# A change to a kernel

A Trainium2 kernel in raw Bass. Each change is traced through the code before it is run; then its result is given, and at the end why.

## The inputs

From the reference program:

~~~python
D_MODEL = 1024
BATCH = 1
SEQ = 1024
DEPTH = 1
D_MIX = D_MODEL
SSM_WIDTH = D_MIX // 2
SSM_GROUP = 16
SSM_GROUPS = SSM_WIDTH // SSM_GROUP
SSM_STATE = 64
MLA_HEADS = 4
QK_NOPE = 128
QK_ROPE = 64
QK_DIM = QK_NOPE + QK_ROPE
V_HEAD = 128
MLA_WIDTH = MLA_HEADS * V_HEAD
Q_LORA = 256
KV_LORA = 128
PLE_DIM = 256
ROPE_THETA = 10000.0
Q_BLOCK = 128
LN_EPS = 1e-5
RMS_EPS = 1e-6
DT_MIN = 1e-3
DT_MAX = 1e-1
MAX_POS_OFFSET = 4096
DEEPNORM_ALPHA = (2 * DEPTH) ** 0.25
DEEPNORM_BETA = (8 * DEPTH) ** -0.25
IN_SPLITS = (SSM_WIDTH, SSM_WIDTH, Q_LORA, KV_LORA, QK_ROPE, MLA_WIDTH)
D_IN = sum(IN_SPLITS)
IN_SPLIT_POINTS = tuple(int(v) for v in np.cumsum(IN_SPLITS)[:-1])
GRID_W = 64
HEAD_DIM = 64
N_HEADS_DIL = 8
N_HEADS_NA = 8
WIDTH_DIL = N_HEADS_DIL * HEAD_DIM
WIDTH_NA = N_HEADS_NA * HEAD_DIM
DIL_PATTERNS = ((128, 1), (512, 4), (2048, 16))
QUERY_BLOCK = 64
NA_ROWS_MAX = 8
NA_COLS = 16
T5_BUCKETS = 32
T5_MAX_DISTANCE = 1024
D_FF = 2816
CONV_WIDTH = 3
def setup_inputs(seed=0):
    out = dict(first_inputs(seed))
    for name, value in second_inputs(seed + 1).items():
        if name != "x":
            out[name + "_2"] = value
    return out
def setup_inputs(seed=0):
    import zlib
    import numpy as np
    out = dict(_drawn_inputs(seed))
    spreads = {}
    factors = {'a_re': 64.0,
     'a_im': 64.0,
     'log_dt': 64.0,
     'b_re': 64.0,
     'b_im': 64.0,
     'c_re': 64.0,
     'c_im': 64.0,
     'b_glu': 8.0,
     'q_norm_g': 8.0,
     'kv_norm_g': 8.0,
     'g_mix_2': 8.0,
     'g_ffn_2': 3.758,
     'conv_b_2': 8.0,
     'g_final_2': 2.704}
    for name, (base, spread) in spreads.items():
        noise = np.random.default_rng([zlib.crc32(name.encode()), seed]).standard_normal(out[name].shape)
        drawn = base * np.exp(spread * noise) if base else spread * noise
        out[name] = __import__('jax').numpy.asarray(drawn.astype(out[name].dtype))
    for name, factor in factors.items():
        out[name] = (out[name] * factor).astype(out[name].dtype)
    return out
~~~

## The kernel

This version passes the check below. Parts that the changes do not touch are left out, as marked.

~~~python
import math
from contextlib import ExitStack
import numpy as np
import concourse.bass as bass
from concourse import mybir
F32 = mybir.dt.float32
I32 = mybir.dt.int32
F32R = mybir.dt.float32r
ALU = mybir.AluOpType
ACT = mybir.ActivationFunctionType
P = 128
SEQ = 1024
D = 1024
FT = D // P
BANK = 512
PAGE = 1024
RING = 4
PAGES, FRONT = 50, 12
# ... lines 19 to 28 left out
N_UP = 22
# ... lines 30 to 43 left out
def program(nc, t, out):
    with ExitStack() as ctx:
        sems = {}
        def S(name):
            if name not in sems:
                sems[name] = ctx.enter_context(nc.semaphore(name))
            return sems[name]
        front = ctx.enter_context(nc.sbuf_tensor("front", [P, FRONT * PAGE], F32))
        back = ctx.enter_context(nc.sbuf_tensor("back", [P, (PAGES - FRONT) * PAGE], F32))
# ... lines 53 to 60 left out
        ps = ctx.enter_context(nc.psum_tensor("ps", [P, 8, BANK], F32))
        def sb(name, cols, dt=F32):
            return ctx.enter_context(nc.sbuf_tensor(f"sb_{name}", [P, cols], dt))
# ... lines 64 to 71 left out
        ones = sb("ones", P)
        rope_c = sb("rope_c", 2)
        eps = sb("eps", 2)
        csilu = sb("csilu", 8)
# ... lines 76 to 82 left out
        ada_raw = sb("ada_raw", 48)
# ... lines 84 to 90 left out
        ring = pages(0, RING)
# ... lines 92 to 129 left out
        DTAB = [32 * PAGE, 12 * PAGE + 19 * BANK]
# ... lines 131 to 139 left out
        VTR = pages(16, 4)
# ... lines 141 to 163 left out
        ACT_STEP = {"c_ready": 1, "dt_ready": 2, "mag_ready": 3, "sin_ready": 5, "rope_sin": 7}
# ... lines 165 to 177 left out
        def attention_pe(pe, A, bufs, items, per_turn, turns):
            SBUF, PTB = bufs
            n, step, used = len(items), 0, 0
# ... lines 181 to 223 left out
        def attention_dve(dve, A, bufs, items, per_turn, turns, scale, before):
            SBUF, PTB = bufs
            n, step, used = len(items), 0, 0
# ... lines 227 to 320 left out
        def dl_pe(pe):
            for u in range(DL_UNITS + DL_OUT):
                if u < DL_UNITS:
# ... lines 324 to 331 left out
                    for r in range(4):
                        for i in range(2):
                            h = slice(64 * i, 64 * i + 64)
                            at = b * P + 32 * r
# ... lines 336 to 340 left out
                if 0 <= t < DL_UNITS:
                    pe.wait_ge(S("dil_norm"), t + 1)
                    for i in range(2):
                        if t >= 1:
                            pe.wait_ge(S("dil_pt_dve" if i else "dil_pt_act"), t)
                        for j in range(4):
                            at = BANK * i + j * P
# ... lines 348 to 350 left out
                if 0 <= o < DL_UNITS:
# ... lines 352 to 357 left out
                    for j in range(2):
                        for i in range(2):
                            at = (2 * hp + i) * HD
# ... lines 361 to 363 left out
                    if o % 4 == 3:
                        for r in range(4):
                            for j in range(2):
                                for i in range(2):
                                    at = (2 * hp + i) * HD
# ... lines 369 to 440 left out
        def na_pe(pe):
            for u in range(NA_UNITS + OUT_LAG):
# ... lines 443 to 453 left out
                if 0 <= t < NA_UNITS:
                    n = na_unit(t)[3]
                    pe.wait_ge(S("na_norm"), t + 1)
                    for i in range(2):
                        if t >= 1:
                            pe.wait_ge(S("na_pt_dve" if i else "na_pt_act"), t)
                        for j in range(n):
                            at = 384 * i + j * P
# ... lines 462 to 464 left out
                if 0 <= o < NA_UNITS:
# ... lines 466 to 470 left out
                    for j in range(n):
                        for i in range(2):
                            at = (2 * hp + i) * HD
# ... lines 474 to 553 left out
        def tiles_to(N, k):
            names = list(NORMS)
            return sum(NORMS[x] for x in names[:names.index(N)]) + k
# ... lines 557 to 568 left out
        def spread_tiles(pe, x):
            for j in range(4):
                at = slice(32 * j, 32 * j + 32)
                mm = pe.matmul(ps[:, 4 + j, 0:256], pick[at, :], x[at, :], start=True, stop=True)
            return mm
        def norm_pe(pe, N, kts, src, ones_, centered, T, ready=None, parts=FT):
# ... lines 575 to 605 left out
        def norm_act(act, N, kts, src, dst, gain, bias, epscol, centered, T, then=None):
# ... lines 607 to 647 left out
        B_WOUT = 39
        B_WPG = B_WOUT + 16
        B_V1 = B_WPG + 16
        B_QK1 = B_V1 + 4
        B_V2 = B_QK1 + 16
        B_QK2 = B_V2 + 4
# ... lines 654 to 660 left out
        def nth(b):
            return KINDS[:b - B_V1].count(KINDS[b - B_V1])
        @block.sync
        def _(sp):
# ... lines 665 to 685 left out
            def with_ada(base, w, m0, ada0, its):
                with sp.Fori(0, its) as i:
                    blocks_ = []
                    for j in range(4):
                        blocks_ += [tile_of(w, i * 4 + (m0 + j)), tile_of(t["w_ada"], i * 4 + (ada0 + j))]
                    loads(base, i * 8 + base, blocks_)
# ... lines 692 to 715 left out
            def dist_tables(hp):
                for i in range(2):
                    at, a = (2 * hp + i) * 1024, DTAB[hp % 2] + 864 * i
# ... lines 719 to 749 left out
            stage(B_DOWN + 20, 2, 1, lambda i: [tile_of(t["w_down"], 20 + j) for j in range(2)])
            for k in range(FT):
# ... lines 752 to 760 stand in the diff
                pool.dma_start(TM[s * GC:(s + 1) * GC, :, s * GC:P], GSB[0:GC, :, 0:P - s * GC])\
                    .then_inc(S("tm_landed"), 16)
            pool.wait_ge(S("dve_step"), DVE_STEP["tables_built"])
            pool.wait_ge(S("x_in_dram"), 16)
            for s in range(STEP):
# ... lines 766 to 773 stand in the diff
                               UU[s * GC:(s + 1) * GC, :, :]).then_inc(S("y_in_dram"), 16)
            pool.wait_ge(S("y_in_dram"), 16 * STEP)
# ... lines 776 to 778 left out
            pool.wait_ge(S("norm_ready"), tiles_to("q_norm", 2))
# ... lines 780 to 784 left out
            def split(b, i=0, per=0):
                n, more = nth(b), KINDS[b - B_V1:b - B_V1 + per].count("split")
                pool.wait_ge(S(f"w_landed{b % RING}"), i * (16 * per // RING) + 16 * (b // RING + 1))
                if (n >= 2 or per) and b < B_DOWN + 2:
                    pool.wait_ge(S("w_used"), i * more + (B_V1 + n - 1))
                elif b >= B_DOWN + 2:
                    pool.wait_ge(S("down_used"), 2 * (b - B_DOWN) - 2)
                raw = ring[:, b % RING, :]
                pool.tensor_tensor(WR[n % 2], raw, zero[:, 0:1].to_broadcast((P, PAGE)), ALU.add)\
                    .then_inc(S("w_high"), 1)
                pool.wait_ge(S("w_high"), i * more + (n + 1))
                pool.tensor_tensor(WR[2 + n % 2], raw, WR[n % 2].bitcast(F32),
                                   ALU.subtract).then_inc(S("w_split"), 1)
            def split_stage(b0, per, its):
                kinds = KINDS[b0 - B_V1:b0 - B_V1 + per]
                for j in range(per):
                    if kinds[j] == "split":
                        split(b0 + j)
                if its > 1:
                    with pool.Fori(1, its) as i:
                        for j in range(per):
                            if kinds[j] == "split":
                                split(b0 + j, i, per)
# ... lines 808 to 811 left out
            pool.wait_ge(S("relb_ones"), 2)
            pool.dma_start(relb[0:32, :], t["rel_bias"]).then_inc(S("relb_landed"), 16)
# ... lines 814 to 828 stand in the diff
            split_stage(B_WOUT2, 4, 2)
            split_stage(B_UP, 4, N_UP // 2)
            for b in range(B_DOWN, B_DOWN + N_UP):
                split(b)
        @block.scalar
        def _(act):
# ... lines 835 to 845 left out
            act.activation(csilu[:], VV("c"), ACT.Silu).then_inc(S("act_step"), 1)
            act.wait_ge(S("ssm_landed"), 16)
            act.activation(sm(3), sm(2), ACT.Exp).then_inc(S("act_step"), 1)
            act.wait_ge(S("dve_step"), DVE_STEP["dt_are"])
            act.activation(sm(6), sm(4), ACT.Exp).then_inc(S("act_step"), 1)
            act.wait_ge(S("dve_step"), DVE_STEP["theta_reduced"])
            act.activation(sm(7), sm(5), ACT.Sin).then_inc(S("act_step"), 1)
            act.activation(sm(8), sm(5), ACT.Sin, scale=0.5).then_inc(S("act_step"), 1)
            act.wait_ge(S("eps_set"), 2)
            norm_act(act, "ln_emb", FT, lambda k: XN[:, k, :], lambda k: XN[:, k, :],
                     lambda k: V("ln_emb_g", k), lambda k: V("ln_emb_b", k), 0, True, TEMPS_1)
            def z(tile, dst, func):
                act.wait_ge(S("z_tile"), tile + 1)
                src = two(2 * (tile % 2))
                if tile < 4:
# ... lines 861 to 881 stand in the diff
                               ps[:, 5 + x % 2, :], ACT.Copy).then_inc(S("ssm_ps_read"), 1)
            for x in range(8, 16):
                r, odd = (x - 8) // 2, x % 2
                act.wait_ge(S("ssm_ps"), x + 1)
                act.activation(GSB[0:GC, 8 * r + odd:8 * r + 8:2, :],
                               ps[0:GC, 5 + x % 2, :].rearrange("p (g n) -> p g n", g=4), ACT.Copy)\
# ... lines 888 to 894 stand in the diff
                act.wait_ge(S("ssm_ps"), x + 1)
                act.activation(SS[:, i, 4 * q4:4 * q4 + 4, :].rearrange("p q n -> p (q n)"),
                               ps[:, 5 + x % 2, :], ACT.Copy).then_inc(S("ssm_ps_read"), 1)
# ... lines 898 to 904 stand in the diff
            for x in range(24, 32):
                r, odd = (x - 24) // 2, x % 2
                act.wait_ge(S("ssm_ps"), x + 1)
                act.activation(UU[:, 8 * r + odd:8 * r + 8:2, :],
                               ps[:, 5 + x % 2, :].rearrange("p (g n) -> p g n", g=4), ACT.Copy)\
# ... lines 910 to 915 left out
            for m in range(4):
                act.wait_ge(S("kv_tile"), m + 1)
                act.activation(KN[:, m, :], two(2 * (m % 2)), ACT.Copy).then_inc(S("kv_free"), 1)
            for kt in range(8):
                act.wait_ge(S("kv_tile"), 4 + kt + 1)
                act.activation(VT[:, kt, :], ps[:, kt % 4, :], ACT.Copy).then_inc(S("kv_free"), 1)
            for m in range(4):
                act.wait_ge(S("q_tile"), m + 1)
                act.activation(QN[:, m, :], two(2 * (m % 2)), ACT.Copy).then_inc(S("q_free"), 1)
# ... lines 925 to 933 left out
            attention_act(act, "mla", BUFS_1, mla_items()[0], MLA_SCALE)
# ... lines 935 to 950 stand in the diff
                act.wait_ge(S(ready), count)
                act.activation(HH[k], src[:, k, :], ACT.Copy).then_inc(S("h_high"), 1)
            act.wait_ge(S("gains_made"), 1)
            act.wait_ge(S("norm_ready"), tiles_to("ln_1", FT))
            act.dma_start(x_spill, X2).then_inc(S("x2_spilled"), 16)
            norm_act(act, "rms_mix", FT, lambda k: X2[:, k, :], lambda k: HV[:, k, :],
                     lambda k: gains[:, k:k + 1], lambda k: ada[:, k:k + 1], 1, False, TEMPS_3,
                     lambda k: high(k, "norm_ready", tiles_to("rms_mix", k + 1), HV))
# ... lines 959 to 963 left out
            act.activation(near[:, 191:256], ps[0:HEADS2, 5, 447:512], ACT.Copy).then_inc(S("dist_free"), 1)
            act.activation(near[:, 256:320], ps[0:HEADS2, 6, 0:64], ACT.Copy).then_inc(S("dist_free"), 1)
            act.activation(every4.rearrange("p (b x) -> p b x", b=4)[:, 0], far[:, 0], ACT.Copy).then_inc(S("dist_free"), 1)
            act.activation(every4[:, 128:239], far[:, 1, 0:111], ACT.Copy).then_inc(S("dist_free"), 1)
            act.activation(every4[:, 272:384], far[:, 2, 16:128], ACT.Copy).then_inc(S("dist_free"), 1)
# ... lines 969 to 975 stand in the diff
                    if m < 4 and A == "na":
                        act.activation(QN2[:, m, :].rearrange("p (m r c) -> p m r c", m=8, c=8), by_tile(src),
                                       ACT.Copy, scale=HD ** -0.5).then_inc(S("na_qk_free"), 1)
                    elif m < 4:
                        act.activation(DQ[:, m, :].rearrange("p (b r j) -> p b r j", b=8, r=4),
                                       src.rearrange("p (b j r) -> p b r j", b=8, r=4),
                                       ACT.Copy, scale=HD ** -0.5).then_inc(S("dil_qk_free"), 1)
# ... lines 983 to 1000 stand in the diff
                    for half in range(2):
                        act.wait_ge(S("gate_tile"), i * 8 + (2 * j + half + 1))
                        if not (isinstance(i, int) and i == 0 and j < 2):
# ... lines 1004 to 1020 left out
                     lambda k: high(k, "norm_ready", tiles_to("rms_ffn", k + 1), HV2))
            def up_body(i):
                for j in range(2):
                    for half in range(2):
# ... lines 1025 to 1028 left out
                        act.activation(UPB[:, 2 * j + half, :], two(4 * j + 2 * half), ACT.Identity,
                                       scale=one(conv, n + (2 + half) * N_UP),
# ... lines 1031 to 1053 left out
        def _(dve):
# ... lines 1055 to 1223 left out
            dve.wait_ge(S("norm_ready"), tiles_to("q_norm", 2))
# ... lines 1225 to 1251 left out
            for i in range(2):
                for j in range(4):
                    m = 4 * i + j
                    dve.wait_ge(S("wo_tile"), m + 1)
                    dve.scalar_tensor_tensor(XN[:, m, :], XN[:, m, :], ALPHA, two(2 * (m % 2)),
                                             ALU.mult, ALU.add).then_inc(S("u_ready"), 1)
            for i in range(2):
                for j in range(4):
                    m = 4 * i + j
                    dve.wait_ge(S("pg_free"), m + 1)
                    tt(page(24 + m % 2), page(24 + m % 2), PP[:, m, :], ALU.mult)
                    dve.tensor_tensor(X2[:, m, :], XN[:, m, :], page(24 + m % 2), ALU.add)\
                        .then_inc(S("ple_ready"), 1)
                    dve.wait_ge(S("ple_ready"), m + 1)
                    if m:
                        if m > 1:
                            dve.wait_ge(S("tile_added"), m - 1)
# ... lines 1269 to 1275 stand in the diff
            norm_dve(dve, "rms_mix", FT, lambda k: X2[:, k, :], lambda k: HV[:, k, :], False, TEMPS_3)
            def low(base, src):
                for k in range(FT):
                    dve.wait_ge(S("h_high"), base + k + 1)
# ... lines 1280 to 1282 left out
            dve.wait_ge(S("norm_scaled"), tiles_to("rms_mix", FT))
# ... lines 1284 to 1294 left out
                    .then_inc(S("na_v_dve"), 1)
            for m in range(8):
# ... lines 1297 to 1303 stand in the diff
            def merge_body(i):
                for j in range(4):
# ... lines 1306 to 1311 left out
                    dve.tensor_tensor(pg(MRG, i * 4 + j), a, b, ALU.add).then_inc(S("gate_used"), 1)
# ... lines 1313 to 1317 left out
            for m in range(FT):
                dve.wait_ge(S("wo2_tile"), m + 1)
                dve.scalar_tensor_tensor(X3[:, m, :], two(2 * (m % 2)), ada[:, 16 + m:17 + m], X3[:, m, :],
                                         ALU.mult, ALU.add).then_inc(S("x3_ready"), 1)
# ... lines 1322 to 1343 left out
            for kk in range(2 * N_UP + 1):
                if kk in (N_UP + 1, 2 * N_UP):
# ... lines 1346 to 1348 left out
                    for j in range(4):
                        x = X4[:, 4 * g + j, :]
                        dve.scalar_tensor_tensor(x, two(2 * j), ada[:, 40 + 4 * g + j:41 + 4 * g + j], x,
                                                 ALU.mult, ALU.add).then_inc(S("x4_ready"), 1)
# ... lines 1353 to 1360 left out
            norm_dve(dve, "final", FT, lambda k: X4[:, k, :], lambda k: X4[:, k, :], False, TEMPS_4)
        @block.tensor
# ... lines 1363 to 1372 stand in the diff
                                       start=start and k == 0, stop=stop and k == kts - 1)
# ... lines 1374 to 1403 stand in the diff
                if x >= 2:
# ... lines 1405 to 1410 left out
            for x in range(8, 16):
# ... lines 1412 to 1414 left out
                for j in range(4):
                    q = 4 * r + j
                    for i in range(2):
# ... lines 1418 to 1424 stand in the diff
                q4, i = (x - 16) // 2, x % 2
                for j in range(4):
                    q = 4 * q4 + j
                    for g2 in range(2):
                        mm = pe.matmul(ps[64 * g2:64 * g2 + 64, 5 + x % 2, j * P:(j + 1) * P],
# ... lines 1430 to 1436 stand in the diff
                pe.wait_ge(S("ssm_ps_read"), x - 1)
                r, odd = (x - 24) // 2, x % 2
                h = slice(64 * odd, 64 * odd + 64)
                for j in range(4):
# ... lines 1441 to 1443 left out
                    for i in range(2):
# ... lines 1445 to 1451 stand in the diff
            norm_pe(pe, "q_norm", 2, None, ones_q[:], False, TEMPS_2)
            pe.wait_ge(S("norm_ready"), tiles_to("kv_norm", 1))
            b = B_UKV
            block_landed(B_UKV)
            for m in range(4):
                if m >= 2:
                    pe.wait_ge(S("kv_free"), m - 1)
                tile(2 * (m % 2), b % RING, lambda k: CKV, kts=1, at=m * P).then_inc(S("kv_tile"), 1)
            for kt in range(8):
# ... lines 1461 to 1464 left out
                mm = pe.matmul(ps[:, kt % 4, :], CKV[:, kt * P:(kt + 1) * P], ring[:, b % RING, BANK:2 * BANK],
                               start=True, stop=True).then_inc(S("kv_tile"), 1)
            pe.wait_ge(S("kv_tile"), 12)
            pe.sem_inc(S("w_used"), 1)
            pe.wait_ge(S("norm_ready"), tiles_to("q_norm", 2))
# ... lines 1470 to 1477 left out
            pe.sem_inc(S("w_used"), 1)
# ... lines 1479 to 1487 left out
            pe.sem_inc(S("w_used"), 1)
            pe.wait_ge(S("yg_ready"), 4)
            pe.wait_ge(S("qr_free"), 2)
            for m in range(4):
# ... lines 1492 to 1494 left out
                mm = tile(2 * (m % 2), (B_GLU + m // 2) % RING, lambda k: YF[:, k, :], kts=4,
                          at=(m % 2) * P, step=2 * P)
                mm.then_inc(S("glu_tile"), 1)
                if m % 2:
                    pe.wait_ge(S("glu_tile"), m + 1)
                    pe.sem_inc(S("w_used"), 1)
# ... lines 1501 to 1505 left out
            for m in range(8):
                block_landed(B_PP + m // 4)
                if m >= 2:
                    pe.wait_ge(S("pp_free"), m - 1)
                mm = tile(2 * (m % 2), (B_PP + m // 4) % RING, lambda k: PT_IN[:, k, :], kts=2,
                          at=(m % 4) * P, step=BANK)
                mm.then_inc(S("pp_tile"), 1)
                if m % 4 == 3:
                    pe.wait_ge(S("pp_tile"), m + 1)
# ... lines 1515 to 1526 stand in the diff
            pe.wait_ge(S("norm_scaled"), tiles_to("rms_mix", FT))
            pe.wait_ge(S("relb_landed"), 16)
            pe.wait_ge(S("onehot_landed"), 16)
            for x in range(4):
                mm = pe.matmul(ps[0:HEADS2, 4 + x, :], relb[0:33, :], page(20, 2)[0:33, x * BANK:(x + 1) * BANK],
# ... lines 1532 to 1539 stand in the diff
                        for nt in range(2):
                            mm = pe.matmul(ps[:, bank + nt, :], WR[slot + w_][:, k * P:(k + 1) * P],
                                           x_[k][:, nt * BANK:(nt + 1) * BANK],
                                           start=k == 0 and n == 0, stop=k == FT - 1 and n == 2)
                            if give_back and k == 0 and n == 0 and nt == 0:
                                mm.then_inc(S(give_back), 1)
                return mm
            def values_turned(A, s):
                if A == "na":
                    src, bank = lambda j: VTR[:, j, s * P:(s + 1) * P], 5 + s % 2
                else:
                    bank = 5 + s % 3
# ... lines 1552 to 1554 left out
                        first = P * (s - 7) - 64 if s < 15 else (0, 1, 6, 7)[s - 15] * P
                        src = lambda j: DVT[:, j, first:first + P]
# ... lines 1557 to 1588 stand in the diff
                    pe.wait_ge(S("w_split"), n + 1)
                    for k in range(2):
                        if A == "dil":
                            pe.wait_ge(S("h_split"), 2 * b + k + 1)
                        for j in range(4):
                            for m, (w_, x_) in enumerate(((0, HH), (0, HL), (2, HH))):
                                for nt in range(2):
                                    at = k * BANK + j * P
                                    mm = pe.matmul(ps[:, 2 * j + nt, :], WR[n % 2 + w_][:, at:at + P],
# ... lines 1598 to 1600 left out
                                    if b > 0 and k == 0 and j == 0 and m == 0 and nt == 0:
                                        mm.then_inc(S("w_used"), 1)
                            if b == 3 and k == 1:
                                mm.then_inc(S(f"{A}_v_tiles"), 1)
# ... lines 1605 to 1622 stand in the diff
            def turns_of(b, i, per):
                return i * (per // RING) + b // RING
            def merge_body(i):
                first = isinstance(i, int) and i == 0
                for j in range(4):
                    for half in range(2):
                        n = nth(B_MERGE + 3 * j + half)
# ... lines 1630 to 1632 left out
                        back = "w_used" if half else None if first and j == 0 else "raw_used"
                        tile3(2 * half, n % 2, back).then_inc(S("gate_tile"), 1)
                    b = B_MERGE + 3 * j + 2
                    block_landed(b, turns_of(b, i, 12))
                    if not (first and j == 0):
                        pe.wait_ge(S("branch_read"), i * 8 + 2 * j)
                    tile(4, b % RING, lambda k: OAT[:, k, :], kts=4, give_back=True)
                    tile(6, b % RING, lambda k: ONT[:, k, :], kts=4, at=4 * P).then_inc(S("branch_tile"), 1)
# ... lines 1641 to 1644 left out
            pe.sem_inc(S("raw_used"), 1)
# ... lines 1646 to 1655 left out
                    tile3(2 * (j % 2), n % 2, None if start else "w_used", FT if start else None)\
# ... lines 1657 to 1661 left out
            pe.sem_inc(S("w_used"), 1)
# ... lines 1663 to 1673 left out
                        tile3(4 * j + 2 * half, n % 2, None if start else "w_used", 2 * FT if start else None)\
# ... lines 1675 to 1679 left out
            pe.sem_inc(S("w_used"), 1)
            pe.wait_ge(S("ffn_ready"), N_UP)
            for kk in range(2 * N_UP):
# ... lines 1683 to 1686 left out
                for m in range(4):
                    if k == 0 and g == 1:
                        pe.wait_ge(S("x4_ready"), m + 1)
                    for q, (w_, x_) in enumerate(((0, 0), (0, 2), (2, 0))):
                        for nt in range(2):
                            at = kk % 2 * BANK + m * P
# ... lines 1693 to 1787 left out
~~~

## The check

Each version is built for the chip and then run in the instruction-level simulator with its race detector on. The run must end, and the outputs must be finite and agree with the reference within bounds. A version can fail by a data race, a semaphore race, a deadlock, NaN or inf, wrong values, a read of memory that it has not written, or a refusal by the build. The simulator fills memory that was never written with NaN and refuses most reads of bytes that still belong to an earlier tile.

## Change 1, to the kernel above

~~~diff
--- before.py
+++ after.py
@@ -752,9 +752,29 @@
                 sp.wait_ge(S("norm_ready"), tiles_to("final", k + 1))
                 sp.dma_start(out[k * P:(k + 1) * P, :], X4[:, k, :]).then_inc(S("out_written"), 16)
             sp.wait_ge(S("out_written"), 16 * FT)
+        ADA_BLOCKS = [2 * i + 1 for i in range(16)] + [B_WOUT + 2 * i + 1 for i in range(16)] + \
+            [b0 + 2 * i + 1 for b0 in (B_QK1, B_QK2) for i in range(8)]
+        ADA_STAGES = [(0, 16), (16, 8), (24, 8), (32, 8), (40, 8)]
+        def ada_given(a):
+            return ADA_BLOCKS[a] + 1 if a < 32 else a - 31
         @block.gpsimd
         def _(pool):
+            def ada_sum(a):
+                b = ADA_BLOCKS[a]
+                x = ring[:, b % RING, :]
+                pool.wait_ge(S(f"w_landed{b % RING}"), 16 * (b // RING + 1))
+                rows = x.rearrange("p (k n) -> p k n", k=FT)
+                pool.tensor_tensor(rows, rows, csilu[:].unsqueeze(2).to_broadcast((P, FT, P)), ALU.mult)\
+                    .then_inc(S("ada_step"), 1)
+                for s, w in enumerate((512, 256)):
+                    pool.wait_ge(S("ada_step"), 3 * a + s + 1)
+                    pool.tensor_tensor(x[:, 0:w], x[:, 0:w], x[:, w:2 * w], ALU.add).then_inc(S("ada_step"), 1)
+                pool.wait_ge(S("ada_step"), 3 * a + 3)
+                pool.tensor_tensor(x[:, 0:P], x[:, 0:P], x[:, P:2 * P], ALU.add).then_inc(S("ada_summed"), 1)
             pool.memset(TM, 0.0).then_inc(S("tm_zero"), 1)
+            pool.wait_ge(S("act_step"), ACT_STEP["c_ready"])
+            for a in range(8):
+                ada_sum(a)
             pool.wait_ge(S("tm_zero"), 1)
             pool.wait_ge(S("dve_step"), DVE_STEP["g_skip"])
             for s in range(STEP):
@@ -766,8 +786,11 @@
                 pool.dma_start(UU[s * GC:(s + 1) * GC, :, :],
                                x_dram.rearrange("(g c) t -> c g t", c=GC)[:, :, s * CHUNKS:(s + 1) * CHUNKS])\
                     .then_inc(S("u_landed"), 16)
+            for a in range(8, 15):
+                ada_sum(a)
             pool.wait_ge(S("dve_step"), DVE_STEP["states_ready"])
             pool.dma_start(page(47).bitcast(I32), t["pos"].partition_broadcast(P)).then_inc(S("pos_landed"), 16)
+            ada_sum(15)
             pool.wait_ge(S("ssm_ps_read"), 32)
             for s in range(STEP):
                 pool.dma_start(y_dram.rearrange("(g c) t -> c g t", c=GC)[:, :, s * CHUNKS:(s + 1) * CHUNKS],
@@ -814,15 +837,21 @@
             pool.wait_ge(S("kr_landed"), 64)
             pool.wait_ge(S("mla_out_read"), 32)
             pool.dma_start(page(20, 2)[0:33, :], t["onehot"]).then_inc(S("onehot_landed"), 16)
+            for a in range(16, 32):
+                ada_sum(a)
             pool.wait_ge(S("ple_ready"), 8)
             split_stage(B_V1, 4, 1)
-            split_stage(B_QK1, 8, 2)
+            for j in range(8):
+                split(B_QK1 + 2 * j)
+                ada_sum(32 + j)
             dl_pool(pool)
             pool.wait_ge(S("dil_out_read"), 8)
             for k in range(4):
                 pool.memset(NB[:, k // 2, k % 2, 0], MASKED).then_inc(S("na_bias_empty"), 1)
             split_stage(B_V2, 4, 1)
-            split_stage(B_QK2, 8, 2)
+            for j in range(8):
+                split(B_QK2 + 2 * j)
+                ada_sum(40 + j)
             na_pool(pool)
             pool.wait_ge(S("na_out"), NA_UNITS)
             split_stage(B_MERGE, 12, 2)
@@ -861,21 +890,15 @@
                     dst = dst.rearrange("p (s n) -> p n s", s=STEP)
                     src = src.rearrange("p (n s) -> p n s", s=STEP)
                 act.activation(dst, src, func).then_inc(S("z_free"), 1)
-            def ada_read(group, last_block):
-                if group < 8:
-                    act.wait_ge(S("w_used"), last_block + 1)
-                else:
-                    act.wait_ge(S("raw_used"), 4 * (group - 7))
-                act.activation(ada_raw[:, 4 * group:4 * group + 4], ps[:, 4, 0:4], ACT.Copy)\
-                    .then_inc(S("ada_read"), 1)
+            def ada_read(a0, n):
+                act.wait_ge(S("ada_done"), ADA_STAGES.index((a0, n)) + 1)
+                act.activation(ada_raw[:, a0:a0 + n], ps[:, 4, 0:n], ACT.Copy, scale=float(D)).then_inc(S("ada_read"), 1)
             for tile in range(4):
                 z(tile, XS[:, tile, :], ACT.Copy)
-            ada_read(0, 7)
             act.wait_ge(S("z_free"), 4)
             act.dma_start(x_dram.rearrange("(k p) t -> p k t", p=P), XS).then_inc(S("x_in_dram"), 16)
             for tile in range(4, 8):
                 z(tile, GS[:, tile - 4, :], ACT.Silu)
-            ada_read(1, 15)
             for x in range(8):
                 act.wait_ge(S("ssm_ps"), x + 1)
                 act.activation(PW[:, 2 * x:2 * x + 2, :, :].rearrange("p q i n -> p (q i n)"),
@@ -888,7 +911,6 @@
                     .then_inc(S("ssm_ps_read"), 1)
             for tile in range(8, 12):
                 z(tile, CQ[:, tile - 8, :] if tile < 10 else (CKV if tile == 10 else KR), ACT.Copy)
-            ada_read(2, 23)
             act.wait_ge(S("u_landed"), 16 * STEP)
             for x in range(16, 24):
                 q4, i = (x - 16) // 2, x % 2
@@ -898,7 +920,7 @@
             act.wait_ge(S("tm_landed"), 16 * STEP)
             for tile in range(12, 16):
                 z(tile, GM[:, tile - 12, :], ACT.Silu)
-            ada_read(3, 31)
+            ada_read(0, 16)
             act.wait_ge(S("dve_step"), DVE_STEP["angle_reduced"])
             act.activation(SIN, COS, ACT.Sin).then_inc(S("act_step"), 1)
             act.activation(page(47), COS, ACT.Sin, scale=0.5).then_inc(S("act_step"), 1)
@@ -935,16 +957,13 @@
             for m in range(8):
                 act.wait_ge(S("pp_tile"), m + 1)
                 act.activation(PP[:, m, :], two(2 * (m % 2)), ACT.Copy).then_inc(S("pp_free"), 1)
-            ada_read(4, B_WOUT + 7)
-            ada_read(5, B_WOUT + 15)
+            ada_read(16, 8)
             for m in range(8):
-                if m == 4:
-                    ada_read(6, B_WPG + 7)
                 act.wait_ge(S("pg_tile"), m + 1)
                 if m >= 2:
                     act.wait_ge(S("ple_ready"), m - 1)
                 act.activation(page(24 + m % 2), two(2 * (m % 2)), ACT.Sigmoid).then_inc(S("pg_free"), 1)
-            ada_read(7, B_WPG + 15)
+            ada_read(24, 8)
             norm_act(act, "ln_1", FT, lambda k: X2[:, k, :], lambda k: X2[:, k, :],
                      lambda k: V("ln_g", k), lambda k: V("ln_b", k), 0, True, TEMPS_3)
             def high(k, ready, count, src):
@@ -969,7 +988,7 @@
             act.activation(every4[:, 384:512], far[:, 3], ACT.Copy).then_inc(S("dist_free"), 1)
             act.wait_ge(S("dist_free"), 6)
             act.dma_start(dist_dram, page(22)[0:HEADS2, :]).then_inc(S("dist_in_dram"), 16)
-            def qk_tiles(A, group, base):
+            def qk_tiles(A, a0):
                 for m in range(8):
                     act.wait_ge(S(f"{A}_qk_tile"), m + 1)
                     src = two(2 * (m % 2))
@@ -983,18 +1002,17 @@
                     else:
                         keys = K2 if A == "na" else DK
                         act.activation(keys[:, m - 4, :], src, ACT.Copy).then_inc(S(f"{A}_qk_free"), 1)
-                    if m % 4 == 3:
-                        ada_read(group + m // 4, base + 8 * (m // 4) + 7)
+                ada_read(a0, 8)
             for j in range(2):
                 act.wait_ge(S("dil_v_tiles"), j + 1)
                 act.activation(DVT[:, j, :], two(2 * j), ACT.Copy).then_inc(S("dil_v_act"), 1)
-            qk_tiles("dil", 8, B_QK1)
+            qk_tiles("dil", 32)
             dl_act(act)
             for j in range(2):
                 act.wait_ge(S("na_v_tiles"), j + 1)
                 act.activation(VTR[:, j, :].rearrange("p (m r c) -> p m r c", m=8, c=8), by_tile(two(2 * j)), ACT.Copy)\
                     .then_inc(S("na_v_act"), 1)
-            qk_tiles("na", 10, B_QK2)
+            qk_tiles("na", 40)
             na_act(act)
             def merge_body(i):
                 for j in range(4):
@@ -1269,7 +1287,7 @@
                         dve.tensor_tensor(X2_SUM, X2_SUM if m > 1 else X2[:, 0, :], X2[:, m, :], ALU.add)\
                             .then_inc(S("tile_added"), 1)
             norm_dve(dve, "ln_1", FT, lambda k: X2[:, k, :], lambda k: X2[:, k, :], True, TEMPS_3)
-            dve.wait_ge(S("ada_read"), 8)
+            dve.wait_ge(S("ada_read"), 3)
             tt(ada[:, 0:32], ada_raw[:, 0:32], VV("b_ada")[:, 0:32], ALU.add)
             link(dve.scalar_tensor_tensor(gains[:, 0:8], ada[:, 8:16], 1.0, VV("g_mix"), ALU.add, ALU.mult))
             dve.sem_inc(S("gains_made"), 1)
@@ -1297,7 +1315,7 @@
                 dve.wait_ge(S("na_v_turned"), m + 1)
                 dve.tensor_copy(V2[:, m, :], ps[:, 5 + m % 2, :]).then_inc(S("na_v_ready"), 1)
             na_dve(dve)
-            dve.wait_ge(S("ada_read"), 12)
+            dve.wait_ge(S("ada_read"), 5)
             tt(ada[:, 32:48], ada_raw[:, 32:48], VV("b_ada")[:, 32:48], ALU.add)
             link(dve.scalar_tensor_tensor(gains[:, 8:16], ada[:, 32:40], 1.0, VV("g_ffn"), ALU.add, ALU.mult))
             dve.sem_inc(S("gains_made"), 1)
@@ -1363,10 +1381,13 @@
         def _(pe):
             def block_landed(b, q=None):
                 pe.wait_ge(S(f"w_landed{b % RING}"), 16 * (b // RING + 1) if q is None else q * 16 + 16)
-            def tile(bank, slot, rhs, kts=FT, at=0, start=True, stop=True, k0=0, step=P, give_back=False, ready=None):
+            def tile(bank, slot, rhs, kts=FT, at=0, start=True, stop=True, k0=0, step=P, give_back=False, ready=None,
+                     between=None):
                 for k in range(kts):
                     if ready:
                         ready(k)
+                    if between and k == kts // 2:
+                        between()
                     for nt in range(2):
                         mm = pe.matmul(ps[:, bank + nt, :], ring[:, slot, at + k * step:at + k * step + P],
                                        rhs(k0 + k)[:, nt * BANK:(nt + 1) * BANK],
@@ -1374,30 +1395,36 @@
                         if give_back and k == 0 and nt == 0:
                             mm.then_inc(S("w_used"), 1)
                 return mm
-            def four_with_ada(i, base, group, done, free, rhs, ready=None):
-                for j in range(4):
-                    b = base + 2 * j
-                    block_landed(b, 2 * i + b // RING)
-                    if not (isinstance(i, int) and i == 0) or j >= 2:
-                        pe.wait_ge(S(free), 4 * i + (j - 1))
-                    tile(2 * (j % 2), b % RING, rhs, ready=ready if j == 0 else None).then_inc(S(done), 1)
-                    b += 1
-                    block_landed(b, 2 * i + b // RING)
-                    if j == 0 and not (isinstance(group, int) and group == 0):
-                        pe.wait_ge(S("ada_read"), group)
-                    for k in range(FT):
-                        mm = pe.matmul(ps[:, 4, j:j + 1], ring[:, b % RING, k * P:(k + 1) * P],
-                                       csilu[:, k:k + 1], start=k == 0, stop=k == FT - 1)
-                        if k in (0, FT - 1):
-                            mm.then_inc(S("w_used"), 1)
+            def ada_column(a, back):
+                pe.wait_ge(S("ada_summed"), a + 1)
+                a0, n = [x for x in ADA_STAGES if x[0] <= a][-1]
+                if a == a0 and a > 0:
+                    pe.wait_ge(S("ada_read"), ADA_STAGES.index((a0, n)))
+                pe.matmul(ps[:, 4, a - a0:a - a0 + 1], ring[:, ADA_BLOCKS[a] % RING, 0:P], ones[:, 0:1],
+                          start=True, stop=True).then_inc(S(back), 1)
+            def ada_last(a, back, half_back):
+                pe.wait_ge(S("ada_summed"), a + 1)
+                n = [x for x in ADA_STAGES if x[0] <= a][-1][1]
+                x, o = ring[:, ADA_BLOCKS[a] % RING, 0:P], ps[:, 4, n - 1:n]
+                pe.matmul(o[0:64, :], x[:, 0:64], ones[:, 0:1], start=True, stop=True).then_inc(S(half_back), 1)
+                pe.matmul(o[64:P, :], x[:, 64:P], ones[:, 0:1], start=True, stop=True).then_inc(S(back), 1)
+                pe.wait_ge(S(back), ada_given(a))
+                pe.sem_inc(S("ada_done"), 1)
+            def with_ada(tiles, base, a0, done, free, rhs, ready=None):
+                for m in range(*tiles):
+                    b = base + 2 * m
+                    block_landed(b)
+                    if m >= 2:
+                        pe.wait_ge(S(free), m - 1)
+                    tile(2 * (m % 2), b % RING, rhs, ready=ready if m == 0 else None, give_back=m > 0,
+                         between=(lambda: ada_column(a0 + m - 1, "w_used")) if m else None).then_inc(S(done), 1)
             pe.wait_ge(S("ones_set"), 1)
             norm_pe(pe, "ln_emb", FT, lambda k: XN[:, k, :], ones[:], True, TEMPS_1,
                     lambda k: pe.wait_ge(S(f"x_landed{k // 2}"), 16))
             pe.wait_ge(S("act_step"), ACT_STEP["c_ready"])
             xn = lambda k: XN[:, k, :]
-            four_with_ada(0, 0, 0, "z_tile", "z_free", xn,
-                          lambda k: pe.wait_ge(S("norm_ready"), tiles_to("ln_emb", k + 1)))
-            four_with_ada(1, 0, 1, "z_tile", "z_free", xn)
+            with_ada((0, 8), 0, 0, "z_tile", "z_free", xn,
+                     lambda k: pe.wait_ge(S("norm_ready"), tiles_to("ln_emb", k + 1)))
             pe.wait_ge(S("dve_step"), DVE_STEP["w_table"])
             pe.wait_ge(S("ident_landed"), 16)
             for x in range(8):
@@ -1418,7 +1445,7 @@
                         mm = pe.matmul(ps[0:GC, 5 + x % 2, j * P:(j + 1) * P], KB[h, i, q, :],
                                        CP[h, i, q, 0:P], start=i == 0, stop=i == 1)
                 mm.then_inc(S("ssm_ps"), 1)
-            four_with_ada(2, 0, 2, "z_tile", "z_free", xn)
+            with_ada((8, 12), 0, 0, "z_tile", "z_free", xn)
             pe.wait_ge(S("u_landed"), 16 * STEP)
             for x in range(16, 24):
                 pe.wait_ge(S("ssm_ps_read"), x - 1)
@@ -1430,7 +1457,8 @@
                                        PW[:, q, i, 64 * g2:64 * g2 + 64], UU[:, 2 * q + g2, :],
                                        start=True, stop=True)
                 mm.then_inc(S("ssm_ps"), 1)
-            four_with_ada(3, 0, 3, "z_tile", "z_free", xn)
+            with_ada((12, 16), 0, 0, "z_tile", "z_free", xn)
+            ada_last(15, "w_used", "w_used")
             pe.wait_ge(S("dve_step"), DVE_STEP["states_ready"])
             pe.wait_ge(S("tm_landed"), 16 * STEP)
             for x in range(24, 32):
@@ -1445,7 +1473,7 @@
                         mm = pe.matmul(o, CP[h, i, q, GC:GC + P], SS[h, i, q, :], start=False, stop=i == 1)
                 mm.then_inc(S("ssm_ps"), 1)
             pe.wait_ge(S("z_free"), 16)
-            pe.wait_ge(S("ada_read"), 4)
+            pe.wait_ge(S("ada_read"), 1)
             pe.wait_ge(S("ssm_ps_read"), 32)
             norm_pe(pe, "kv_norm", 1, None, ones_kv[:], False, TEMPS_2)
             pe.wait_ge(S("norm_scaled"), tiles_to("kv_norm", 1))
@@ -1515,12 +1543,12 @@
                     pe.sem_inc(S("w_used"), 1)
             pe.wait_ge(S("pp_free"), 8)
             mixed = lambda k: GS[:, k, :] if k < 4 else GM[:, k - 4, :]
-            four_with_ada(0, B_WOUT, 4, "wo_tile", "u_ready", mixed)
-            four_with_ada(1, B_WOUT, 5, "wo_tile", "u_ready", mixed)
+            with_ada((0, 8), B_WOUT, 16, "wo_tile", "u_ready", mixed)
+            ada_last(23, "w_used", "w_used")
             pe.wait_ge(S("u_ready"), 8)
-            four_with_ada(0, B_WPG, 6, "pg_tile", "pg_free", xn)
-            four_with_ada(1, B_WPG, 7, "pg_tile", "pg_free", xn)
-            pe.wait_ge(S("ada_read"), 8)
+            with_ada((0, 8), B_WPG, 24, "pg_tile", "pg_free", xn)
+            ada_last(31, "w_used", "w_used")
+            pe.wait_ge(S("ada_read"), 3)
             norm_pe(pe, "ln_1", FT, lambda k: X2_SUM, ones[:], True, TEMPS_3,
                     lambda k: pe.wait_ge(S("tile_added"), FT - 1), 1)
             norm_pe(pe, "rms_mix", FT, None, ones[:], False, TEMPS_3)
@@ -1532,8 +1560,10 @@
                                start=True, stop=True)
             mm.then_inc(S("dist_tile"), 1)
             pe.wait_ge(S("dist_free"), 6)
-            def tile3(bank, slot, give_back=None, waits=None):
+            def tile3(bank, slot, give_back=None, waits=None, between=None):
                 for k in range(FT):
+                    if between and k == FT // 2:
+                        between()
                     if waits is not None:
                         pe.wait_ge(S("h_split"), waits + k + 1)
                     for n, (w_, x_) in enumerate(((0, HH), (0, HL), (2, HH))):
@@ -1557,32 +1587,26 @@
                 for j in range(4):
                     mm = pe.transpose(ps[:, bank, j * P:(j + 1) * P], src(j), ident[:])
                 mm.then_inc(S(f"{A}_v_turned"), 1)
-            def qk_tiles(A, i, base, group):
+            def qk_tiles(A, base, a0):
                 sets, banks = (8, 2) if A == "na" else (19, 3)
-                for j in range(4):
-                    b = base + 8 * i + 2 * j
-                    n = nth(b)
+                for m in range(8):
+                    n = nth(base + 2 * m)
                     pe.wait_ge(S("w_split"), n + 1)
-                    if 4 * i + j >= 2:
-                        pe.wait_ge(S(f"{A}_qk_free"), 4 * i + j - 1)
+                    if m >= 2:
+                        pe.wait_ge(S(f"{A}_qk_free"), m - 1)
                     else:
-                        pe.wait_ge(S(f"{A}_v_act"), j + 1)
-                    tile3(2 * (j % 2), n % 2).then_inc(S(f"{A}_qk_tile"), 1)
-                    block_landed(b + 1)
-                    if j == 0:
-                        pe.wait_ge(S("ada_read"), group)
+                        pe.wait_ge(S(f"{A}_v_act"), m + 1)
+                    tile3(2 * (m % 2), n % 2, "w_used" if m else None,
+                          between=(lambda: ada_column(a0 + m - 1, "raw_used")) if m else None)\
+                        .then_inc(S(f"{A}_qk_tile"), 1)
+                    if m == 0:
                         pe.wait_ge(S(f"{A}_v_dve"), 2)
-                    for k in range(FT):
-                        mm = pe.matmul(ps[:, 4, j:j + 1], ring[:, (b + 1) % RING, k * P:(k + 1) * P],
-                                       csilu[:, k:k + 1], start=k == 0, stop=k == FT - 1)
-                        if k in (0, FT - 1):
-                            mm.then_inc(S("w_used" if k == 0 else "raw_used"), 1)
-                    m = 4 * i + j
-                    pe.wait_ge(S(f"{A}_v_act"), 2)
+                        pe.wait_ge(S(f"{A}_v_act"), 2)
                     for s in range(sets * m // 8, sets * (m + 1) // 8):
                         if s >= banks:
                             pe.wait_ge(S(f"{A}_v_ready"), s - banks + 1)
                         values_turned(A, s)
+                ada_last(a0 + 7, "raw_used", "w_used")
             def values(A, base):
                 for b in range(4):
                     n = nth(base + b)
@@ -1605,18 +1629,16 @@
                 pe.wait_ge(S(f"{A}_v_tiles"), 4)
                 pe.sem_inc(S("w_used"), 1)
             values("dil", B_V1)
-            qk_tiles("dil", 0, B_QK1, 8)
-            qk_tiles("dil", 1, B_QK1, 9)
+            qk_tiles("dil", B_QK1, 32)
             pe.wait_ge(S("dil_qk_free"), 8)
-            pe.wait_ge(S("ada_read"), 10)
+            pe.wait_ge(S("ada_read"), 4)
             pe.wait_ge(S("dil_v_ready"), 19)
             dl_pe(pe)
             pe.wait_ge(S("dil_out_read"), 8)
             values("na", B_V2)
-            qk_tiles("na", 0, B_QK2, 10)
-            qk_tiles("na", 1, B_QK2, 11)
+            qk_tiles("na", B_QK2, 40)
             pe.wait_ge(S("na_qk_free"), 8)
-            pe.wait_ge(S("ada_read"), 12)
+            pe.wait_ge(S("ada_read"), 5)
             pe.wait_ge(S("na_v_ready"), 8)
             na_pe(pe)
             pe.wait_ge(S("na_out_read"), 8)
~~~

### Trace

1. The hunks, in order.
- Builder names: `ADA_BLOCKS` (48 block numbers), `ADA_STAGES`, `ada_given`.
- Pool: `ada_sum(a)` multiplies a ring slot by `csilu` and folds it. It touches `ring`, `w_landed*`, `ada_step` and `ada_summed`. Calls cover 0-7, 8-14, 15, 16-31, 32-39 and 40-47, the last two interleaved with `split`.
- ACT: `ada_read(a0, n)` reads bank 4 columns 0:n with scale D, five times instead of twelve. `qk_tiles` loses its inner reads.
- DVE: the `ada_read` thresholds 8 and 12 become 3 and 5.
- PE: `four_with_ada` becomes `ada_column`, `ada_last` and `with_ada`. `tile` and `tile3` gain `between`. `qk_tiles` runs over 8 tiles. `w_used`, `raw_used` and `ada_done` are incremented, and the `ada_read` waits are renumbered.

2. Arithmetic of `ada_sum`. `rows` is [128, 8, 128], and `csilu[:].unsqueeze(2)` broadcasts to the same shape. The folds are 0:512 += 512:1024, 0:256 += 256:512 and 0:128 += 128:256. The result is the sum over k of w[p, k, n] * csilu[p, k]. The matmul then sums over p with `ones[:, 0:1]`. The old form summed the same products.
Is `ones` equal to 1? Its memset is left out. The same tensor feeds `norm_pe` over D features, beside separate `ones_kv` and `ones_q`, and the new read has `scale=float(D)`. All of this fits 1/1024, which is exact in fp32. It cannot be confirmed from the printed lines.

3. Pool ordering. The Trainium skill's GPSIMD page warns that consecutive Pool instructions are not a barrier between cores. Each fold here stays inside a partition and also waits. For a=0 the multiply makes `ada_step` 1, the fold waits 1 and makes 2, the next waits 2 and makes 3, and the last waits 3. For a=47 the waits are 142, 143 and 144, and three increments per block give exactly these. `csilu` is covered by `act_step >= 1`, the first ACT increment. Operands are fp32 SBUF, with no PSUM access from Pool.

4. Ring release in the first stage. For m=1, tile block 2 gives `w_used` 1 on its first matmul, which follows all of tile 0 (block 0). At k=4 `ada_column(0)` waits `ada_summed >= 1` and gives 2 for block 1. After m=7 the count is 14, after m=11 it is 22, and after m=15 it is 30. `ada_last(15)` adds two: the first half proves block 30 done and the second block 31. `ada_given(15)` = 31+1 = 32, which matches. The TensorE page states that matmuls complete in program order, so each increment stands for all earlier reads. A reload of an ada slot is therefore behind both the Pool writes (through `ada_summed`) and the PE read.

5. Does the later release starve the loader? Tile m needs block 2m, whose slot held block 2m-4, so the count must be 2m-3. Tile m-1 brings it to 2m-2. For m=2, 1 is needed and 2 is given. For m=15, 27 is needed and 28 is given. Block 2m+1 needs 2m-2, also given. The loader's wait lines are left out, but one release per reused slot is satisfied, and so is a wait for a pair.

6. Pool position against PE in stage one. Sums 0-7 precede the TM copies. Block 15 needs count 12, reached in tile 6, and nothing up to tile 7 needs TM. `g_skip` follows the later ssm work. Tile 9 needs `ada_summed >= 9`, and Pool reaches `ada_sum(8)` after `tables_built` and `x_in_dram`. ACT issues the latter after z 0-3, before it needs anything new.
Could `tables_built` need tile 9? The DVE lines are left out. PE's `u_landed` wait follows tiles 8-11, so the old order does not exclude it by itself. However, x 8-15 are read before z 8, and nothing printed links these tables to z tiles 8-11.
Sum 15 waits `states_ready`, which comes after the SS copies x 16-23. ACT and PE finish those before tile 12. ACT blocks in `ada_read(0, 16)` until `ada_last(15)`, and the visible prerequisites of `states_ready` are already issued. No visible cycle exists.

7. Blocks 16-31. `B_WOUT` is 39, so ada blocks are 40, 42, ..., 54, then 56 to 70. PE enters with 39, and seven pairs plus the two halves give 55 = `ada_given(23)`. The next stage gives 71 = `ada_given(31)` = `B_V1`. Pool reaches `ada_sum(16)` after `mla_out_read >= 32` and before `ple_ready`. That placement is needed, because PE needs the sums to produce `ple_ready`. An earlier `relb_ones` wait stands in front, and its producer is left out. No printed WOUT or PLE line produces it, so this leaves a small doubt and no finding.

8. Bank 4. The PSUM page says a start matmul clears bits over the bank but not data, and every ada matmul is a complete group. Columns 0-15 therefore survive one another. `between` runs while a tile group is open in banks 0-3, a different zero region. Ssm uses banks 5 and 6 in the printed lines, and `values_turned` uses 5-7 (dil) or 5-6 (na). Column 0 follows tile 0, whose `ready` waits all eight `ln_emb` outputs. Column 16 waits `ada_read >= 1`, 24 waits 2, 32 waits 3 and 40 waits 4. Column 32 also follows the m=0 waits for `dil_v_dve` and `dil_v_act` 2, so the value partials in bank 4 have been read.

9. Can ACT read before the matmuls end? `ada_last` waits on its `back` count before `sem_inc(S("ada_done"), 1)`, so the sequencer-only increment comes after completion. This guards against exactly the case that the PSUM page warns of. For a=39, `raw_used` is 7+1 = 8 = 39-31. For a=47 it is 16. The two half matmuls write partitions 0:64 and 64:128 at legal column positions. PE's next users of bank 4 wait `ada_read` 1, 3, 4 or 5 where the norms or attentions begin.

10. Split stages. `split(B_QK1 + 2 * j)` has n = 4+j and waits `w_used >= B_V1 + 3 + j`. After `values` the count is `B_V1`+4, and tile m>0 adds one. Split j+1 wants `B_V1`+4+j, supplied by tile j's first matmul (j=0: by `values`). Tile j needs split j and `ada_summed` through 31+j, which Pool did before split j. Tile 1: `w_split >= 6`, then column 32 with `ada_summed >= 33`. Tile 7: `w_split >= 12`, then column 38. The half increment supplies the eighth `w_used`, so V2 begins at `B_V1`+12. NA repeats this with n = 16+j. `w_high` waits n+1 remain cumulative, and unrolled `w_landed` turns use the absolute b.
Block `B_QK1`+5 needs `raw_used` 1, given in tile 1, which uses only the earlier split of `B_QK1`+2. No cycle.

11. Consumers. `ada_read >= 3` covers columns 0:16, 16:24 and 24:32, which DVE adds as `ada_raw[:, 0:32]`. 5 covers 32:48. ACT reads dil's columns after its eighth qk copy, and PE's `ada_last` needs `ada_summed`, `dil_v_ready` and the copies before it, which ACT does not hold back. The lambdas using `m` are called inside the same trip, so late binding does no harm.

12. Weighing. No count disagrees. The riskiest new access is Pool's in-place rewrite of a ring slot that PE reads and the loader refills. It is closed by `pe.wait_ge(S("ada_summed"), a + 1)` and the increment on the column matmul. What remains is a hang through an unseen DVE or loader wait, or an unexpected value of `ones`. The forecast is that the version should pass.

Verdict before the run: it passes the check (chance of passing: 86 in 100).

### Result

The version passed the check. It also gave the right result on a Trainium2 chip.

## Why change 1 passed

A near version failed with a data race:

~~~text
PsumBankConflict: PSUM bank conflict (core 0): Activation READ(ps) and the earlier PE WRITE(ps) both use PSUM bank 4, partitions 0-31, and nothing orders them: the earlier instruction is PE instruction #504 and engine Activation is only synchronized with PE instructions through #503.
Prior Instruction I-6188 :  PE Matmult wait:S[ada_summed]>=16 out=[dt.float32@ps_set+2055:[[4096, 64], [1, 1]]] in=[dt.float32@sb_ones_set:[[128, 128], [1, 1]], dt.float32@front_set+3072:[[12288, 128], [1, 64]]] start_tensor_calc=True stop_tensor_calc=True tile_size=(128, 64) tile_position=(0, 0)  update:S[w_used]++1
[cut]
~~~

From that version to this one (the hunks that bear on the fault; 14 others are left out):

~~~diff
--- before.py
+++ after.py
@@ -755,4 +755,7 @@
         ADA_BLOCKS = [2 * i + 1 for i in range(16)] + [B_WOUT + 2 * i + 1 for i in range(16)] + \
             [b0 + 2 * i + 1 for b0 in (B_QK1, B_QK2) for i in range(8)]
+        ADA_STAGES = [(0, 16), (16, 8), (24, 8), (32, 8), (40, 8)]
+        def ada_given(a):
+            return ADA_BLOCKS[a] + 1 if a < 32 else a - 31
         @block.gpsimd
         def _(pool):
@@ -888,12 +891,7 @@
                     src = src.rearrange("p (n s) -> p n s", s=STEP)
                 act.activation(dst, src, func).then_inc(S("z_free"), 1)
-            def ada_read(group, last_block):
-                if group < 8:
-                    act.wait_ge(S("w_used"), last_block + 1)
-                else:
-                    act.wait_ge(S("raw_used"), 4 * (group - 7))
-                at = 4 * (group % 2)
-                act.activation(ada_raw[:, 4 * group:4 * group + 4], ps[:, 4, at:at + 4], ACT.Copy)\
-                    .then_inc(S("ada_read"), 1)
+            def ada_read(a0, n):
+                act.wait_ge(S("ada_done"), ADA_STAGES.index((a0, n)) + 1)
+                act.activation(ada_raw[:, a0:a0 + n], ps[:, 4, 0:n], ACT.Copy, scale=float(D)).then_inc(S("ada_read"), 1)
             for tile in range(4):
                 z(tile, XS[:, tile, :], ACT.Copy)
@@ -925,6 +921,5 @@
             for tile in range(12, 16):
                 z(tile, GM[:, tile - 12, :], ACT.Silu)
-            ada_read(2, 23)
-            ada_read(3, 31)
+            ada_read(0, 16)
             act.wait_ge(S("dve_step"), DVE_STEP["angle_reduced"])
             act.activation(SIN, COS, ACT.Sin).then_inc(S("act_step"), 1)
@@ -1405,14 +1396,19 @@
                             mm.then_inc(S("w_used"), 1)
                 return mm
-            def ada_column(a, back, half_back=None):
+            def ada_column(a, back):
                 pe.wait_ge(S("ada_summed"), a + 1)
-                if a % 4 == 0 and a >= 8:
-                    pe.wait_ge(S("ada_read"), a // 4 - 1)
-                x, o = ring[:, ADA_BLOCKS[a] % RING, 0:P], ps[:, 4, a % 8:a % 8 + 1]
-                if half_back is None:
-                    pe.matmul(o, x, ones[:, 0:1], start=True, stop=True).then_inc(S(back), 1)
-                    return
+                a0, n = [x for x in ADA_STAGES if x[0] <= a][-1]
+                if a == a0 and a > 0:
+                    pe.wait_ge(S("ada_read"), ADA_STAGES.index((a0, n)))
+                pe.matmul(ps[:, 4, a - a0:a - a0 + 1], ring[:, ADA_BLOCKS[a] % RING, 0:P], ones[:, 0:1],
+                          start=True, stop=True).then_inc(S(back), 1)
+            def ada_last(a, back, half_back):
+                pe.wait_ge(S("ada_summed"), a + 1)
+                n = [x for x in ADA_STAGES if x[0] <= a][-1][1]
+                x, o = ring[:, ADA_BLOCKS[a] % RING, 0:P], ps[:, 4, n - 1:n]
                 pe.matmul(o[0:64, :], x[:, 0:64], ones[:, 0:1], start=True, stop=True).then_inc(S(half_back), 1)
                 pe.matmul(o[64:P, :], x[:, 64:P], ones[:, 0:1], start=True, stop=True).then_inc(S(back), 1)
+                pe.wait_ge(S(back), ada_given(a))
+                pe.sem_inc(S("ada_done"), 1)
             def with_ada(tiles, base, a0, done, free, rhs, ready=None):
                 for m in range(*tiles):
@@ -1463,5 +1459,5 @@
                 mm.then_inc(S("ssm_ps"), 1)
             with_ada((12, 16), 0, 0, "z_tile", "z_free", xn)
-            ada_column(15, "w_used", "w_used")
+            ada_last(15, "w_used", "w_used")
             pe.wait_ge(S("dve_step"), DVE_STEP["states_ready"])
             pe.wait_ge(S("tm_landed"), 16 * STEP)
~~~

The easiest place to break is ACT's read of PSUM bank 4, where PE gathers the ada columns. `ada_last` issues the last two half matmuls, waits `pe.wait_ge(S(back), ada_given(a))` (32 for a=15), and only then does `pe.sem_inc(S("ada_done"), 1)`. ACT reads each stage once, after `ada_done`. PE's next stage first waits `ada_read`, as do the norms and attentions.

In the near version, ACT read groups of four columns while PE was still filling the rest of bank 4. The message's write is at offset 2055 = 4*512 + 7, with 64 columns of weights and `ada_summed>=16`: the first half of column 15. The ACT instruction is not printed. Likely it is `ada_read(2, 23)`, reading columns 0:4. Its wait, `w_used` at 24, was met in tile 12. ACT's sync through #503 likely comes from `z_tile` 16, the last matmul before #504. `ada_read(3, 31)` waits for 32, which the second half supplies.

The deciding rule is in the message and the PSUM page: two engines need an order per bank and quadrant, even on disjoint columns. The kernel before the change made PE wait `ada_read` before each next group. The near version's chip behaviour is not run.

The trace in hindsight. The forecast was right. Step 9 decided it: the completion wait before `ada_done`, and the `ada_read` waits before PE's next use of bank 4. Step 8 supplied the stage waits 1, 2, 3 and 4. Step 12 ranked Pool's ring rewrite as riskiest, whereas the near version broke at the bank 4 read. Steps 2, 5, 6, 7 and 10 leaned on left-out lines: the value of `ones`, the loader's waits, the producers of `tables_built` and `relb_ones`, and `KINDS`. The pass settles these doubts for the simulator, and the right result on the chip agrees for that run.

To carry over. When matmul results of several groups are gathered in one PSUM bank and another engine reads them, check that each read is ordered against every PE write to that bank and quadrant, not only the writes to the columns read.
